# Down-projection weight combinations: how the second weight block is added into the resident weight tiles

A Trainium2 kernel in Tile, reviewed for correctness before it was run.

## The reference

~~~python
import math
import jax, jax.numpy as jnp
from jax import lax
import numpy as np
D_MODEL = 2048
BATCH = 1
SEQ = 512
DEPTH = 1
CHUNK = 64
Q_BLOCK = 128
SB_HEADS = 8
SB_HEAD_DIM = 128
D_SB = SB_HEADS * SB_HEAD_DIM
D_CONV = D_MODEL // 2
CONV_WIDTH = 31
D_FF = 4 * D_MODEL
EPS = 1e-6
IN_SPLITS = (D_SB, D_SB, D_SB, D_CONV, D_CONV, D_MODEL, D_MODEL)
D_IN = sum(IN_SPLITS)
kernel_name = "stickbreak_conformer_gated_hybrid"
def rmsnorm(x, g):
    xf = x.astype(jnp.float32)
    y = xf * lax.rsqrt(jnp.mean(xf * xf, axis=-1, keepdims=True) + EPS)
    return (y * g.astype(jnp.float32)).astype(x.dtype)
def layernorm(x, g, b):
    xf = x.astype(jnp.float32)
    mu = jnp.mean(xf, axis=-1, keepdims=True)
    var = jnp.mean(jnp.square(xf - mu), axis=-1, keepdims=True)
    y = (xf - mu) * lax.rsqrt(var + EPS)
    return (y * g.astype(jnp.float32) + b.astype(jnp.float32)).astype(x.dtype)
def stick_breaking_attention(q, k, v):
    b, s, h, dh = q.shape
    scale = 1.0 / math.sqrt(dh)
    outs = []
    for i in range(s // Q_BLOCK):
        t0, t1 = i * Q_BLOCK, (i + 1) * Q_BLOCK
        qb = q[:, t0:t1]
        kb = k[:, :t1]
        vb = v[:, :t1]
        z = jnp.einsum('bqhd,bkhd->bhqk', qb, kb).astype(jnp.float32) * scale
        tq = t0 + jnp.arange(Q_BLOCK)[:, None]
        sk = jnp.arange(t1)[None, :]
        mask = sk < tq
        log_1m = jnp.where(mask, jax.nn.log_sigmoid(-z), 0.0)
        suffix = lax.cumsum(log_1m, axis=3, reverse=True) - log_1m
        a = jnp.where(mask, jnp.exp(jax.nn.log_sigmoid(z) + suffix), 0.0)
        outs.append(jnp.einsum('bhqk,bkhd->bqhd', a.astype(vb.dtype), vb))
    return jnp.concatenate(outs, axis=1)
def causal_depthwise_conv(u, w, bias):
    c = u.shape[-1]
    y = lax.conv_general_dilated(
        u, w.reshape(CONV_WIDTH, 1, c).astype(u.dtype),
        window_strides=(1,), padding=[(CONV_WIDTH - 1, 0)],
        dimension_numbers=('NWC', 'WIO', 'NWC'), feature_group_count=c)
    return y + bias
def setup_inputs(seed: int = 0) -> dict:
    key = jax.random.key(seed)
    ks = jax.random.split(key, 17)
    L = DEPTH
    nrm = lambda k, shape, fan_in: jax.random.normal(k, shape, jnp.float32) * (fan_in ** -0.5)
    gain = lambda k, shape: 1.0 + 0.02 * jax.random.normal(k, shape, jnp.float32)
    small = lambda k, shape: 0.02 * jax.random.normal(k, shape, jnp.float32)
    return {
        "x": jax.random.normal(ks[0], (BATCH, SEQ, D_MODEL), jnp.float32),
        "g_pre_mix": gain(ks[1], (L, D_MODEL)),
        "w_in": nrm(ks[2], (L, D_MODEL, D_IN), D_MODEL),
        "b_in": small(ks[3], (L, D_IN)),
        "w_dw": nrm(ks[4], (L, CONV_WIDTH, D_CONV), CONV_WIDTH),
        "b_dw": small(ks[5], (L, D_CONV)),
        "g_conv_ln": gain(ks[6], (L, D_CONV)),
        "b_conv_ln": small(ks[7], (L, D_CONV)),
        "w_sb_out": nrm(ks[8], (L, D_SB, D_MODEL), D_SB),
        "w_conv_out": nrm(ks[9], (L, D_CONV, D_MODEL), D_CONV),
        "w_o": nrm(ks[10], (L, D_MODEL, D_MODEL), D_MODEL),
        "g_post_mix": gain(ks[11], (L, D_MODEL)),
        "g_pre_mlp": gain(ks[12], (L, D_MODEL)),
        "w_up": nrm(ks[13], (L, D_MODEL, D_FF), D_MODEL),
        "w_down": nrm(ks[14], (L, D_FF, D_MODEL), D_FF),
        "g_post_mlp": gain(ks[15], (L, D_MODEL)),
    }
def reference(x, g_pre_mix, w_in, b_in, w_dw, b_dw, g_conv_ln, b_conv_ln,
              w_sb_out, w_conv_out, w_o, g_post_mix, g_pre_mlp, w_up, w_down,
              g_post_mlp):
    b, s, _ = x.shape
    offs = np.cumsum(IN_SPLITS)[:-1].tolist()
    for l in range(DEPTH):
        h = rmsnorm(x, g_pre_mix[l])
        proj = jnp.einsum('bsd,de->bse', h, w_in[l]) + b_in[l]
        q, k, v, glu_a, glu_b, gate_sb, gate_cv = jnp.split(proj, offs, axis=-1)
        hd = (b, s, SB_HEADS, SB_HEAD_DIM)
        o_sb = stick_breaking_attention(q.reshape(hd), k.reshape(hd), v.reshape(hd))
        o_sb = jnp.einsum('bse,ed->bsd', o_sb.reshape(b, s, D_SB), w_sb_out[l])
        u = glu_a * jax.nn.sigmoid(glu_b)
        u = causal_depthwise_conv(u, w_dw[l], b_dw[l])
        u = jax.nn.silu(layernorm(u, g_conv_ln[l], b_conv_ln[l]))
        o_cv = jnp.einsum('bsc,cd->bsd', u, w_conv_out[l])
        merged = jax.nn.sigmoid(gate_sb) * o_sb + jax.nn.sigmoid(gate_cv) * o_cv
        y = jnp.einsum('bsd,de->bse', merged, w_o[l])
        x = x + rmsnorm(y, g_post_mix[l])
        h = rmsnorm(x, g_pre_mlp[l])
        f = jnp.square(jax.nn.relu(jnp.einsum('bsd,df->bsf', h, w_up[l])))
        f = jnp.einsum('bsf,fd->bsd', f, w_down[l])
        x = x + rmsnorm(f, g_post_mlp[l])
    return x
_drawn_inputs = setup_inputs
def setup_inputs(seed=0):
    import zlib
    import numpy as np
    out = dict(_drawn_inputs(seed))
    spreads = {}
    factors = {'g_pre_mix': 2.985,
     'g_conv_ln': 15.006,
     'b_conv_ln': 15.854,
     'g_post_mix': 10.698,
     'g_pre_mlp': 42.163,
     'g_post_mlp': 55.548,
     'b_in': 4.075,
     'b_dw': 5.563}
    for name, (base, spread) in spreads.items():
        noise = np.random.default_rng([zlib.crc32(name.encode()), seed]).standard_normal(out[name].shape)
        drawn = base * np.exp(spread * noise) if base else spread * noise
        out[name] = __import__('jax').numpy.asarray(drawn.astype(out[name].dtype))
    for name, factor in factors.items():
        out[name] = (out[name] * factor).astype(out[name].dtype)
    return out
~~~

## The kernel before

This version deadlocked:

~~~text
DeadlockException: Deadlock detected!
Tile raw_b00_3_1_3_17676 (needed by I-17677, InstDMACopy from kernel.py::510) is waiting for a slot of tag 'raw' of pool 'wpool' (bufs=3); all of that tag's slots are held by raw_b00_3_1_0_17622, raw_b00_3_1_1_17640, raw_b00_3_1_2_17658.
Tile tw3_1_3_17532 (needed by I-17533, InstDMACopy from kernel.py::570) is waiting for a slot of tag 's' of pool 'spool' (bufs=32); all of that tag's slots are held by f3_1_0_16394, f3_1_1_16399, f3_1_2_16404, f3_1_3_16409, f3_1_4_16414, f3_1_5_16419, f3_1_6_16424, f3_1_7_16429, f3_2_0_16578, f3_2_1_16583, f3_2_2_16588, f3_2_3_16593, f3_2_4_16598, f3_2_5_16603, f3_2_6_16608, f3_2_7_16613, f3_3_0_16762, f3_3_1_16767, f3_3_2_16772, f3_3_3_16777, f3_3_4_16782, f3_3_5_16787, f3_3_6_16792, f3_3_7_16797, fb3_0_16880, fb3_2_16889, fb3_4_16898, fb3_6_16907, g2_2_17359, tw3_1_0_17478, tw3_1_1_17496, tw [cut]
If the tiles on a line above must be live at the same time, raise bufs= for their tag or give some of them another tag.
  line 695, in kernel: with tile.TileContext(nc, schedule_with_timeline_sim=True) as tc:
~~~

~~~python
import math
from contextlib import ExitStack
import concourse.bass as bass
import concourse.tile as tile
from concourse import mybir
from concourse._compat import with_exitstack
F32 = mybir.dt.float32
F32R = mybir.dt.float32r
AF = mybir.ActivationFunctionType
ALU = mybir.AluOpType
P = 128
D = 2048
T = 512
KT = D // P
H = 8
DC = 1024
CW = 31
DFF = 8192
EPS = 1e-6
HALF = 8
AHEAD = 1000
WARM = 8
NF = DFF // P
_COLS = {}
_n = 0
for _name, _w in (
    ("g_pre", 16), ("b_q", 8), ("b_k", 8), ("b_a", 8), ("b_b", 8), ("b_gs", 16), ("b_gc", 16),
    ("w_dw", 8 * CW), ("b_dw", 8), ("g_ln", 8), ("b_ln", 8), ("g_post", 16), ("g_pre2", 16),
):
    _COLS[_name] = _n
    _n += _w
NCOL = _n
@with_exitstack
def block_kernel(ctx: ExitStack, tc: tile.TileContext, xT, w_qkgg, w_v, b_v, par, w_sb, w_cv, w_o, w_up, w_dn, g_post2, out):
    nc = tc.nc
    V, S, G, PE = nc.vector, nc.scalar, nc.gpsimd, nc.tensor
    cpool = ctx.enter_context(tc.tile_pool(name="cpool", bufs=1))
    wpool = ctx.enter_context(tc.tile_pool(name="wpool", bufs=3))
    spool = ctx.enter_context(tc.tile_pool(name="spool", bufs=32))
    rpool = ctx.enter_context(tc.tile_pool(name="rpool", bufs=18))
    psg = ctx.enter_context(tc.tile_pool(name="psg", bufs=4, space=bass.MemoryType.PSUM))
    psa = ctx.enter_context(tc.tile_pool(name="psa", bufs=4, space=bass.MemoryType.PSUM))
    def wide(name, dt=F32R):
        return spool.tile([P, 2 * T], dt, tag="s", name=name)
    def st2(name, dt=F32R):
        t = wide(name, dt)
        return t[:, :T], t[:, T:]
    def rt(name, dt=F32):
        return rpool.tile([P, T], dt, tag="r", name=name)
    def et(name, dt=F32):
        return rpool.tile([P, T], dt, tag="e", bufs=4, name=name)
    def pg(name):
        return psg.tile([P, T], F32, tag="pg", name=name)
    def pa(name):
        return psa.tile([P, T], F32, tag="pa", name=name)
    def f32(ap):
        return ap.bitcast(F32)
    def split(hi, lo, src):
        S.activation(hi, src, AF.Copy)
        V.tensor_tensor(out=lo, in0=src, in1=f32(hi), op=ALU.subtract)
    def load_w(src, name):
        with tc.high_priority(offset=AHEAD):
            raw = wpool.tile([P, HALF * P], F32, tag="raw", name=f"raw_{name}")
            nc.sync.dma_start(raw, src)
            hi = wpool.tile([P, HALF * P], F32R, tag="whi", name=f"whi_{name}")
            lo = wpool.tile([P, HALF * P], F32R, tag="wlo", name=f"wlo_{name}")
            split(hi, lo, raw)
        return hi, lo
    def mm3(ps, wh, wl, xh, xl, start, stop):
        PE.matmul(ps, lhsT=wh, rhs=xh, start=start, stop=False)
        PE.matmul(ps, lhsT=wh, rhs=xl, start=False, stop=False)
        PE.matmul(ps, lhsT=wl, rhs=xh, start=False, stop=stop)
    def strip(name, halves, X, bank=pg):
        ps = bank(f"ps_{name}")
        n = len(halves) * HALF
        for i, src in enumerate(halves):
            wh, wl = load_w(src, f"{name}_{i}")
            for k in range(HALF):
                kt = i * HALF + k
                cs = slice(k * P, (k + 1) * P)
                mm3(ps, wh[:, cs], wl[:, cs], X[kt][0], X[kt][1], kt == 0, kt == n - 1)
        return ps
    def strip_in(i, X):
        return strip(f"in{i}", [w_qkgg[i, 0], w_qkgg[i, 1]], X)
    par_sb = cpool.tile([P, NCOL], F32, name="par_sb")
    nc.scalar.dma_start(par_sb[:, :KT], par[:, :KT])
    nc.scalar.dma_start(par_sb[:, KT:], par[:, KT:])
    def col(name, i=0):
        c = _COLS[name] + i
        return par_sb[:, c:c + 1]
    cst = cpool.tile([P, P], F32, name="cst")
    V.memset(cst, 1.0)
    ones = cpool.tile([P, P], F32R, name="ones")
    V.tensor_copy(ones, cst)
    zero = rpool.tile([P, P], F32, tag="dg", bufs=3, name="zero")
    V.memset(zero, 0.0)
    never = cpool.tile([P, P], F32R, name="never")
    G.affine_select(out=never, in_=zero, compare_op=ALU.is_gt, fill=-1e30, base=0, pattern=[[1, P]], channel_multiplier=-1)
    tri = cpool.tile([P, P], F32R, name="tri")
    G.affine_select(out=tri, in_=cst, compare_op=ALU.is_gt, fill=0.0, base=0, pattern=[[-1, P]], channel_multiplier=1)
    ident = cpool.tile([P, P], F32, name="ident")
    G.affine_select(out=ident, in_=cst, compare_op=ALU.is_equal, fill=0.0, base=0, pattern=[[1, P]], channel_multiplier=-1)
    eye = cpool.tile([P, P], F32R, name="eye")
    G.affine_select(out=eye, in_=cst, compare_op=ALU.is_equal, fill=0.0, base=0, pattern=[[1, P]], channel_multiplier=-1)
    epsc = cpool.tile([P, 1], F32, name="epsc")
    V.memset(epsc, EPS)
    def rsqrt4(name, ps, n):
        w = ps.shape[-1]
        v = cpool.tile([P, w], F32, tag="rsv", bufs=2, name=f"{name}_v")
        r = cpool.tile([P, w], F32, name=f"{name}_r")
        q = cpool.tile([P, w], F32, tag="rsq", bufs=2, name=f"{name}_q")
        last = S.activation(q, ps, AF.Sqrt, scale=1.0 / n, bias=epsc)
        V.tensor_scalar(out=v, in0=ps, scalar1=1.0 / n, scalar2=EPS, op0=ALU.mult, op1=ALU.add)
        V.reciprocal(out=r, in_=q)
        V.tensor_tensor(out=q, in0=r, in1=r, op=ALU.mult)
        V.scalar_tensor_tensor(out=q, in0=q, scalar=-0.5, in1=v, op0=ALU.mult, op1=ALU.mult)
        V.scalar_tensor_tensor(out=r, in0=q, scalar=1.5, in1=r, op0=ALU.add, op1=ALU.mult)
        return r, last
    def spread(dst, c4, name):
        w = c4.shape[-1]
        ps = pa(f"{name}_sp")
        for t in range(w):
            dg = rpool.tile([P, P], F32, tag="dg", bufs=3, name=f"{name}_dg{t}")
            V.tensor_scalar(out=dg, in0=ident, scalar1=c4[:, t:t + 1], scalar2=None, op0=ALU.mult)
            PE.matmul(ps[:, t * P:(t + 1) * P], lhsT=cst, rhs=dg, start=True, stop=True)
        S.activation(dst, ps[:, :w * P], AF.Copy)
    def tokcol(srcs, name):
        w = srcs[0].shape[-1] // P
        ps = pa(f"{name}_tc")
        for t in range(w):
            for i, src in enumerate(srcs):
                PE.matmul(ps[:, 2 * t:2 * t + 2], lhsT=src[:, t * P:(t + 1) * P], rhs=cst[:, 0:2], start=(i == 0), stop=(i == len(srcs) - 1))
        return ps[:, 0:2 * w:2]
    def rms(dst, srcs, name):
        c4, last = rsqrt4(name, tokcol(srcs, name), D)
        spread(dst, c4, name)
        return c4, last
    def accum_sq(ssum, src, i, name):
        if i == 0:
            S.activation(ssum, src, AF.Square)
        else:
            sq = et(f"{name}_sq{i}")
            S.activation(sq, src, AF.Square)
            V.tensor_tensor(out=ssum, in0=ssum, in1=sq, op=ALU.add)
    S.preload_act_table_set("sqrt_and_others")
    wrm = rpool.tile([P, T], F32R, tag="r", name="wrm")
    V.tensor_scalar(out=wrm, in0=cst[:, 0:1].to_broadcast([P, T]), scalar1=0.0, scalar2=None, op0=ALU.mult)
    wps = pa("wps")
    for i in range(WARM):
        PE.matmul(wps, lhsT=wrm[:, 0:P], rhs=wrm, start=True, stop=True)
    X = []
    ssx = cpool.tile([P, T], F32, tag="stat", bufs=4, name="ssx")
    def load_x(kt):
        xr = rt(f"xr{kt}")
        nc.sync.dma_start(xr, xT[kt])
        xh, xl = st2(f"x{kt}")
        S.activation(xh, xr, AF.Identity, scale=col("g_pre", kt))
        V.scalar_tensor_tensor(out=xl, in0=xr, scalar=col("g_pre", kt), in1=f32(xh), op0=ALU.mult, op1=ALU.subtract)
        accum_sq(ssx, xr, kt, "ssx")
        X.append((xh, xl))
    def load_wv(g, j):
        raw = wpool.tile([P, 2 * T], F32, tag="raw", name=f"raw_v{g}_{j}")
        hi = wpool.tile([P, 2 * T], F32R, tag="whi", name=f"whi_v{g}_{j}")
        lo = wpool.tile([P, 2 * T], F32R, tag="wlo", name=f"wlo_v{g}_{j}")
        parts = (slice(0, T), slice(T, 2 * T)) if g == 0 and j == 0 else (slice(0, 2 * T),)
        for i, cs in enumerate(parts):
            nc.sync.dma_start(raw[:, cs], w_v[g, j][:, cs])
            split(hi[:, cs], lo[:, cs], raw[:, cs])
            if g == 0:
                load_x(2 * j + i)
        if g == 0 and len(parts) == 1:
            load_x(2 * j + 1)
        return hi, lo
    rstdq = cpool.tile([P, T], F32, tag="stat", bufs=4, name="rstdq")
    rstd1 = cpool.tile([P, T], F32, tag="stat", bufs=4, name="rstd1")
    def v_mm(pss, g, j, wh, wl):
        for kk in range(2):
            kt = 2 * j + kk
            ws = slice(kk * T, (kk + 1) * T)
            for t in range(4):
                ts_ = slice(t * P, (t + 1) * P)
                mm3(pss[t], X[kt][0][:, ts_], X[kt][1][:, ts_], wh[:, ws], wl[:, ws], kt == 0, kt == KT - 1)
    def v_out(pss, g):
        vs = []
        bv = rt(f"bv{g}")
        nc.scalar.dma_start(bv, b_v[g * T:(g + 1) * T].partition_broadcast(P))
        for t in range(4):
            tmp = et(f"vt{g}_{t}")
            V.scalar_tensor_tensor(out=tmp, in0=pss[t], scalar=rcol[:, t:t + 1], in1=bv, op0=ALU.mult, op1=ALU.add)
            vh, vl = st2(f"v{g}_{t}")
            split(vh, vl, tmp)
            vs.append((vh, vl))
        return vs
    pss0 = [pg(f"psv0_{t}") for t in range(4)]
    for j in range(KT // 2):
        wh, wl = load_wv(0, j)
        v_mm(pss0, 0, j, wh, wl)
    with tc.high_priority(offset=AHEAD):
        rcol, last = rms(rstd1, [ssx], "rms1")
    pss1 = [pa(f"psv1_{t}") for t in range(4)]
    for j in range(KT // 2):
        with tc.high_priority(offset=AHEAD):
            wh, wl = load_wv(1, j)
        v_mm(pss1, 1, j, wh, wl)
    with tc.issue_after(last.ins):
        S.preload_act_table_set("natural_log_exp_and_others")
    inv = 1.0 / math.sqrt(P)
    O = []
    V.tensor_scalar(out=rstdq, in0=rstd1, scalar1=inv, scalar2=None, op0=ALU.mult)
    bq = cpool.tile([P, H], F32, name="bq")
    V.tensor_scalar(out=bq, in0=par_sb[:, _COLS["b_q"]:_COLS["b_q"] + H], scalar1=inv, scalar2=None, op0=ALU.mult)
    def qk(i, bias, scale, name):
        ps = strip_in(i, X)
        t = et(f"t_{name}")
        V.tensor_tensor(out=t, in0=ps, in1=scale, op=ALU.mult)
        hi, lo = st2(name)
        S.activation(hi, t, AF.Identity, bias=bias)
        V.scalar_tensor_tensor(out=lo, in0=t, scalar=bias, in1=f32(hi), op0=ALU.add, op1=ALU.subtract)
        return hi, lo
    BLK = {0: (0, 0), 1: (1, 0), 2: (2, 0), 3: (1, 384)}
    WID = (512, 512, 256)
    def attention(h, q, k, vs):
        hd = slice((h % 4) * P, (h % 4 + 1) * P)
        zp = [pa(f"z{h}_{b}") for b in range(3)]
        for kb in range(4):
            b, c0 = BLK[kb]
            n = T - kb * P
            ks = slice(kb * P, (kb + 1) * P)
            mm3(zp[b][:, c0:c0 + n], k[0][:, ks], k[1][:, ks], q[0][:, kb * P:], q[1][:, kb * P:], True, False)
            PE.matmul(zp[b][:, c0:c0 + P], lhsT=eye, rhs=never, start=False, stop=True)
        z, sh, sl = [], [], []
        for b in range(3):
            w = WID[b]
            zt, lt = rt(f"zt{h}_{b}"), rt(f"lt{h}_{b}")
            S.activation(lt[:, :w], zp[b][:, :w], AF.Abs)
            S.activation(lt[:, :w], lt[:, :w], AF.Exp, scale=-1.0)
            S.activation(lt[:, :w], lt[:, :w], AF.Ln, bias=1.0)
            spt = rt(f"sp{h}_{b}")
            V.scalar_tensor_tensor(out=spt[:, :w], in0=zp[b][:, :w], scalar=0.0, in1=lt[:, :w], op0=ALU.max, op1=ALU.add)
            hi, lo = rt(f"sh{h}_{b}", F32R), rt(f"sl{h}_{b}", F32R)
            split(hi[:, :w], lo[:, :w], spt[:, :w])
            V.scalar_tensor_tensor(out=zt[:, :w], in0=zp[b][:, :w], scalar=0.0, in1=lt[:, :w], op0=ALU.min, op1=ALU.subtract)
            z.append(zt)
            sh.append(hi)
            sl.append(lo)
        ah, al = [], []
        sf = [pa(f"sf{h}_{b}") for b in range(3)]
        for b in range(3):
            w = WID[b]
            for kb in range(4):
                if BLK[kb][0] != b:
                    continue
                c0 = BLK[kb][1]
                n = T - kb * P
                todo = [(tri, kb, c0, n)]
                for k2 in range(kb + 1, 4):
                    todo.append((ones, k2, c0 + (k2 - kb) * P, T - k2 * P))
                todo = [(m, src, o, nn) for m, k2, o, nn in todo for src in ((sh, k2), (sl, k2))]
                for i, (m, (src, k2), o, nn) in enumerate(todo):
                    b2, c2 = BLK[k2]
                    PE.matmul(sf[b][:, o:o + nn], lhsT=m, rhs=src[b2][:, c2:c2 + nn], start=(i == 0), stop=(i == len(todo) - 1))
            V.tensor_tensor(out=z[b][:, :w], in0=z[b][:, :w], in1=sf[b][:, :w], op=ALU.subtract)
            e_ = S.activation(z[b][:, :w], z[b][:, :w], AF.Exp)
            hi, lo = rt(f"ah{h}_{b}", F32R), rt(f"al{h}_{b}", F32R)
            split(hi[:, :w], lo[:, :w], z[b][:, :w])
            ah.append(hi)
            al.append(lo)
        po = pa(f"po{h}")
        for kb in range(4):
            b, c0 = BLK[kb]
            n = T - kb * P
            mm3(po[:, kb * P:], vs[kb][0][:, hd], vs[kb][1][:, hd], ah[b][:, c0:c0 + n], al[b][:, c0:c0 + n], kb == 0, kb == 3)
        oh, ol = st2(f"o{h}")
        split(oh, ol, po)
        O.append((oh, ol))
        return e_
    vs0 = v_out(pss0, 0)
    vs1 = v_out(pss1, 1)
    for h in range(H):
        vs = vs0 if h < 4 else vs1
        q = qk(h, bq[:, h:h + 1], rstdq, f"q{h}")
        k = qk(8 + h, col("b_k", h), rstd1, f"k{h}")
        with tc.high_priority(offset=2 * AHEAD):
            last_exp = attention(h, q, k, vs)
    def gated(ps, bias, name):
        t = et(f"gt_{name}")
        V.tensor_tensor(out=t, in0=ps, in1=rstd1, op=ALU.mult)
        gated.last = S.activation(t, t, AF.Sigmoid, bias=bias)
        return t
    s1 = cpool.tile([P, T], F32, tag="stat", bufs=4, name="s1")
    s2 = cpool.tile([P, T], F32, tag="stat", bufs=4, name="s2")
    ACC = []
    bg = []
    def conv(c, u, acc):
        V.tensor_scalar(out=acc, in0=u, scalar1=col("w_dw", c * CW + CW - 1), scalar2=col("b_dw", c), op0=ALU.mult, op1=ALU.add)
        for j in range(CW - 1):
            sft = CW - 1 - j
            V.scalar_tensor_tensor(out=acc[:, sft:], in0=u[:, :T - sft], scalar=col("w_dw", c * CW + j), in1=acc[:, sft:], op0=ALU.mult, op1=ALU.add)
            yield
        if c == 0:
            V.tensor_copy(s1, acc)
        else:
            V.tensor_tensor(out=s1, in0=s1, in1=acc, op=ALU.add)
        yield
    def glu(c):
        psx = strip_in(16 + c, X)
        u = rt(f"u{c}")
        V.tensor_tensor(out=u, in0=psx, in1=rstd1, op=ALU.mult)
        psb = strip_in(24 + c, X)
        if c < 2:
            with tc.issue_after(last_exp.ins):
                sg = gated(psb, col("b_b", c), f"glu{c}")
        else:
            sg = gated(psb, col("b_b", c), f"glu{c}")
        V.scalar_tensor_tensor(out=u, in0=u, scalar=col("b_a", c), in1=sg, op0=ALU.add, op1=ALU.mult)
        acc = rt(f"acc{c}")
        ACC.append(acc)
        bg.append(conv(c, u, acc))
    def drain(n):
        while n > 0 and bg:
            try:
                next(bg[0])
                n -= 1
            except StopIteration:
                bg.pop(0)
    for c in range(8):
        glu(c)
        drain(14)
    SW = []
    def swish():
        mu = cpool.tile([P, T], F32, tag="stat", bufs=4, name="mu")
        mu4 = cpool.tile([P, 4], F32, name="mu4")
        V.tensor_scalar(out=mu4, in0=tokcol([s1], "lnm"), scalar1=1.0 / DC, scalar2=None, op0=ALU.mult)
        spread(mu, mu4, "lnm")
        yield
        for c in range(8):
            V.tensor_tensor(out=ACC[c], in0=ACC[c], in1=mu, op=ALU.subtract)
            accum_sq(s2, ACC[c], c, "lnv")
            yield
            yield
        rl4, _ = rsqrt4("lnr", tokcol([s2], "lnv"), DC)
        spread(mu, rl4, "lnr")
        yield
        for c in range(8):
            V.tensor_tensor(out=ACC[c], in0=ACC[c], in1=mu, op=ALU.mult)
            sg = rt(f"lsg{c}")
            S.activation(sg, ACC[c], AF.Sigmoid, scale=col("g_ln", c), bias=col("b_ln", c))
            S.activation(ACC[c], ACC[c], AF.Identity, scale=col("g_ln", c), bias=col("b_ln", c))
            yield
            V.tensor_tensor(out=sg, in0=sg, in1=ACC[c], op=ALU.mult)
            SW.append(sg)
            yield
    bg.append(swish())
    M = []
    for e in range(KT):
        ps = strip_in(32 + e, X)
        sg = gated(ps, col("b_gs", e), f"gs{e}")
        po = strip(f"sb{e}", [w_sb[e]], O)
        if e % 2 == 0:
            mm = st2(f"m{e}", F32)
        m = mm[e % 2]
        V.tensor_tensor(out=m, in0=po, in1=sg, op=ALU.mult)
        M.append(m)
        drain(14)
    drain(1000)
    U = []
    for c in range(8):
        uh, ul = st2(f"u{c}")
        split(uh, ul, SW[c])
        U.append((uh, ul))
    LEAD = 3
    sgs = {}
    for e in range(KT + LEAD):
        if e < KT:
            ps = strip_in(48 + e, X)
            sgs[e] = gated(ps, col("b_gc", e), f"gc{e}")
            if e == KT - 1:
                with tc.issue_after(gated.last.ins):
                    S.preload_act_table_set("sqrt_and_others")
        if e < LEAD:
            continue
        e -= LEAD
        sg = sgs.pop(e)
        po = strip(f"cv{e}", [w_cv[e]], U)
        V.tensor_tensor(out=sg, in0=po, in1=sg, op=ALU.mult)
        V.tensor_tensor(out=M[e], in0=M[e], in1=sg, op=ALU.add)
    MG = []
    for e in range(KT):
        mh, ml = st2(f"mg{e}")
        split(mh, ml, M[e])
        MG.append((mh, ml))
    def load_s(halves, name):
        w = []
        for i, src in enumerate(halves):
            raw = wpool.tile([P, HALF * P], F32, tag="raw", name=f"raw_{name}_{i}")
            nc.sync.dma_start(raw, src)
            for j in range(2):
                hi, lo = st2(f"w_{name}_{i}{j}")
                split(hi, lo, raw[:, j * T:(j + 1) * T])
                w += [(hi, lo, slice(k * P, (k + 1) * P)) for k in range(4)]
        return w
    ssy = cpool.tile([P, T], F32, tag="stat", bufs=4, name="ssy")
    Y = []
    WUP = {}
    for e in range(KT):
        if e in (6, 8):
            f = (e - 6) // 2
            WUP[f] = load_s([w_up[f, 0], w_up[f, 1]], f"up{f}")
        ps = strip(f"o{e}", [w_o[e, 0], w_o[e, 1]], MG)
        if e % 2 == 0:
            yy = st2(f"y{e}", F32)
        y = yy[e % 2]
        if e < KT - 1:
            accum_sq(ssy, ps, e, "ssy")
        else:
            sql = et("ssy_sql")
            S.activation(sql, ps, AF.Square)
        S.activation(y, ps, AF.Copy)
        Y.append(y)
    rstdy = cpool.tile([P, T], F32, tag="stat", bufs=4, name="rstdy")
    rms(rstdy, [ssy, sql], "rmsy")
    ss1 = cpool.tile([P, T], F32, tag="stat", bufs=4, name="ss1")
    X1, HG = [], []
    for e in range(KT):
        x1 = rt(f"x1_{e}")
        nc.sync.dma_start(x1, xT[e])
        X1.append(x1)
        HG.append(st2(f"h{e}"))
    with tc.manual_schedule(engines={mybir.EngineType.DVE}):
        for i in range(KT + 3):
            if i < KT:
                V.scalar_tensor_tensor(out=Y[i], in0=Y[i], scalar=col("g_post", i), in1=rstdy, op0=ALU.mult, op1=ALU.mult)
            if 0 <= i - 1 < KT:
                e = i - 1
                V.tensor_tensor(out=X1[e], in0=X1[e], in1=Y[e], op=ALU.add)
                S.activation(HG[e][0], X1[e], AF.Identity, scale=col("g_pre2", e))
            if 0 <= i - 3 < KT:
                e = i - 3
                V.scalar_tensor_tensor(out=HG[e][1], in0=X1[e], scalar=col("g_pre2", e), in1=f32(HG[e][0]), op0=ALU.mult, op1=ALU.subtract)
    FIRST = 3
    psu = [pg(f"ps_up{f}") for f in range(FIRST)]
    f = FIRST - 1
    WUP[f] = []
    for i in range(2):
        wh, wl = load_w(w_up[f, i], f"up{f}_{i}")
        WUP[f] += [(wh, wl, slice(k * P, (k + 1) * P)) for k in range(HALF)]
    for kt in range(KT):
        for f in range(FIRST):
            wh, wl, cs = WUP[f][kt]
            mm3(psu[f], wh[:, cs], wl[:, cs], HG[kt][0], HG[kt][1], kt == 0, kt == KT - 1)
    for e in range(KT):
        accum_sq(ss1, X1[e], e, "ss1")
    rstd2 = cpool.tile([P, T], F32, tag="stat", bufs=4, name="rstd2")
    with tc.high_priority(offset=AHEAD):
        rms(rstd2, [ss1], "rms2")
    HT = T // 2
    dpool = ctx.enter_context(tc.tile_pool(name="dpool", bufs=1, space=bass.MemoryType.DRAM))
    x1T = [dpool.tile([P, D], F32, name=f"x1T{t}") for t in range(4)]
    dF = [dpool.tile([P, 7 * HT], F32, name=f"dF{i}") for i in range(NF // 2)]
    for t in range(4):
        for g in range(4):
            ps = pa(f"xt{t}_{g}")
            for j in range(4):
                PE.transpose(ps[:, j * P:(j + 1) * P], X1[4 * g + j][:, t * P:(t + 1) * P], ident)
            xt = et(f"xt{t}_{g}")
            S.activation(xt, ps, AF.Copy)
            nc.sync.dma_start(x1T[t][:, g * T:(g + 1) * T], xt)
    def up_pair(i):
        FF = wide(f"f{i}", F32)
        F = [FF[:, :T], FF[:, T:]]
        for n, f in enumerate((2 * i, 2 * i + 1)):
            ps = psu[f] if f < FIRST else strip(f"up{f}", [w_up[f, 0], w_up[f, 1]], HG, pa if f == 4 else pg)
            r = et(f"fr{f}")
            V.scalar_tensor_tensor(out=r, in0=ps, scalar=0.0, in1=rstd2, op0=ALU.max, op1=ALU.mult)
            S.activation(F[n], r, AF.Square)
        a11, a21, a12, a22 = F[0][:, :HT], F[0][:, HT:], F[1][:, :HT], F[1][:, HT:]
        sw = wide(f"sw{i}", F32)
        s3, s4, s1_, s2_ = [sw[:, n * HT:(n + 1) * HT] for n in range(4)]
        V.tensor_tensor(out=s1_, in0=a22, in1=a21, op=ALU.subtract)
        V.tensor_tensor(out=s3, in0=a11, in1=a21, op=ALU.subtract)
        V.scalar_tensor_tensor(out=s2_, in0=s1_, scalar=-1.0, in1=a11, op0=ALU.mult, op1=ALU.subtract)
        V.scalar_tensor_tensor(out=s4, in0=a12, scalar=-1.0, in1=s2_, op0=ALU.mult, op1=ALU.subtract)
        nc.sync.dma_start(dF[i][:, 0:4 * HT], sw)
        nc.sync.dma_start(dF[i][:, 4 * HT:5 * HT], a11)
        nc.sync.dma_start(dF[i][:, 5 * HT:7 * HT], F[1])
    for i in range(NF // 2):
        up_pair(i)
    KC = 8
    NK = NF // (2 * KC)
    NE = D // (2 * T)
    FORM = {}
    def forms(c, step):
        c0, w = {1: (0, 2 * HT), 2: (3 * HT, 2 * HT), 3: (5 * HT, 2 * HT), 4: (2 * HT, HT)}[step]
        names = {1: ("s3", "s4"), 2: ("s2", "a11"), 3: ("a12", "a22"), 4: ("s1",)}[step]
        for k in range(KC):
            raw = et(f"fraw{c}_{step}_{k}")
            nc.sync.dma_start(raw[:, :w], dF[c * KC + k][:, c0:c0 + w])
            if step < 4:
                hi, lo = st2(f"f{c}_{step}_{k}")
                split(hi, lo, raw)
            else:
                if k % 2 == 0:
                    both = wide(f"fb{c}_{k}")
                hi, lo = [both[:, (2 * (k % 2) + n) * HT:(2 * (k % 2) + n + 1) * HT] for n in range(2)]
                split(hi, lo, raw[:, :HT])
            for n, name in enumerate(names):
                FORM[name, k] = (hi[:, n * HT:(n + 1) * HT], lo[:, n * HT:(n + 1) * HT])
    def wraw(c, e, i, j, m, tag):
        raw = wpool.tile([P, 2 * T], F32, tag="raw", name=f"raw_{tag}{c}_{e}_{m}")
        nc.sync.dma_start(raw, w_dn[c, e, i, j, m])
        return raw
    def grow(t, c, e, i, j, m):
        nc.gpsimd.dma_start(t, w_dn[c, e, i, j, m], accum_op=ALU.add)
    def wsplit(src, name):
        hi = wpool.tile([P, 2 * T], F32R, tag="whi", name=f"whi_{name}")
        lo = wpool.tile([P, 2 * T], F32R, tag="wlo", name=f"wlo_{name}")
        split(hi, lo, src)
        return hi, lo
    def product(m, banks, name, w, start):
        for k2 in range(2):
            k = 2 * m + k2
            ws = slice(k2 * T, (k2 + 1) * T)
            (ah, al), (wh, wl) = FORM[name, k], w
            for t in range(2):
                ts_ = slice(t * P, (t + 1) * P)
                for n, (a, b) in enumerate(((ah, wh), (ah, wl), (al, wh))):
                    PE.matmul(banks[t], lhsT=a[:, ts_], rhs=b[:, ws], start=start and k == 0 and n == 0, stop=k == KC - 1 and n == 2, skip_group_check=True)
    def add(dst, src, sign=ALU.add, first=False):
        if first:
            S.activation(dst, src, AF.Copy)
        else:
            V.tensor_tensor(out=dst, in0=dst, in1=src, op=sign)
    spare = [cpool.tile([P, T], F32, tag="stat", bufs=4, name=f"acc_s{i}") for i in range(2)]
    def acc(name, i):
        return spare.pop() if i >= 18 else rt(name)
    ACC = {}
    ssp = cpool.tile([P, 16], F32, name="ssp")
    g2 = []
    xt = {}
    def square(t, n, src):
        junk = et(f"junk{t}_{n}")
        S.activation(junk, src, AF.Square, accum_out=ssp[:, 4 * t + n:4 * t + n + 1])
    def gain(src, n):
        G.tensor_tensor(out=src, in0=src, in1=g2[n], op=ALU.mult)
    with tc.high_priority(offset=AHEAD):
        for step in range(1, 5):
            forms(0, step)
    for c in range(NK):
        last = c == NK - 1
        for e in range(NE):
            if c == 0:
                for n, name in enumerate(("c", "u", "x", "y", "z")):
                    for t in range(2):
                        ACC[name, e, t] = acc(f"acc_{name}{e}{t}", 10 * e + 2 * n + t)
            A = {name: [ACC[name, e, t] for t in range(2)] for name in "cuxyz"}
            one, two = (pg, pa) if e % 2 == 0 else (pa, pg)
            px, py = [one(f"px{c}_{e}_{t}") for t in range(2)], [one(f"py{c}_{e}_{t}") for t in range(2)]
            pb, pu = [two(f"pb{c}_{e}_{t}") for t in range(2)], [two(f"pu{c}_{e}_{t}") for t in range(2)]
            more = e == NE - 1 and not last
            tag = f"{c}_{e}"
            TW = []
            def run(banks, name, src, start, ahead=AHEAD):
                for m in range(4):
                    with tc.high_priority(offset=ahead):
                        w = wsplit(src(m), f"{name}_{tag}_{m}")
                    product(m, banks, name, w, start)
            def base(m):
                with tc.high_priority(offset=AHEAD):
                    TW.append(wide(f"tw{tag}_{m}", F32))
                    nc.sync.dma_start(TW[m], w_dn[c, e, 1, 1, m])
                return TW[m]
            def grown(i, j):
                def src(m):
                    grow(TW[m], c, e, i, j, m)
                    return TW[m]
                return src
            def plain(i, j):
                return lambda m: wraw(c, e, i, j, m, f"b{i}{j}_")
            def last_sum(m):
                raw = wraw(c, e, 0, 1, m, "t1_")
                grow(raw, c, e, 0, 0, m)
                return raw
            run(px, "s4", base, True)
            run(py, "s3", grown(0, 1), True)
            with tc.high_priority(offset=2 * AHEAD):
                for t in range(2):
                    add(A["z"][t], py[t], first=c == 0)
                    add(A["z"][t], px[t], ALU.subtract)
            if more:
                with tc.high_priority(offset=AHEAD):
                    forms(c + 1, 1)
            run(pb, "a11", plain(0, 0), True)
            run(pu, "s2", grown(0, 0), True)
            with tc.high_priority(offset=2 * AHEAD):
                for t in range(2):
                    add(A["u"][t], pb[t], first=c == 0)
                    add(A["u"][t], pu[t])
                    if last:
                        for name, by in (("x", "u"), ("y", "u"), ("z", "x")):
                            V.tensor_tensor(out=A[name][t], in0=A[name][t], in1=A[by][t], op=ALU.add)
            if more:
                with tc.high_priority(offset=AHEAD):
                    forms(c + 1, 2)
            run(pb, "a12", plain(1, 0), False)
            run(py, "a22", grown(1, 0), False)
            if last and not g2:
                for n in range(4):
                    if n % 2 == 0:
                        gg = st2(f"g2_{n}", F32)
                    g2.append(gg[n % 2])
                    nc.sync.dma_start(g2[n], g_post2[n * T:(n + 1) * T].partition_broadcast(P))
            with tc.high_priority(offset=2 * AHEAD):
                for t in range(2):
                    add(A["c"][t], pb[t], first=c == 0)
                    add(A["y"][t], py[t], first=c == 0)
                    if last:
                        square(t, 2 * e, A["c"][t])
                        square(2 + t, 2 * e, A["y"][t])
                        gain(A["c"][t], 2 * e)
                        gain(A["y"][t], 2 * e)
            if more:
                with tc.high_priority(offset=AHEAD):
                    forms(c + 1, 3)
            run(px, "s1", last_sum, False)
            if last and e == NE - 1:
                for t in range(4):
                    for n in range(4):
                        if n % 2 == 0:
                            xx = st2(f"x1t{t}_{n}", F32)
                        xt[t, n] = xx[n % 2]
                        nc.sync.dma_start(xt[t, n], x1T[t][:, n * T:(n + 1) * T])
            with tc.high_priority(offset=2 * AHEAD):
                for t in range(2):
                    add(A["x"][t], px[t], first=c == 0)
                    if last:
                        square(t, 2 * e + 1, A["x"][t])
                        add(A["z"][t], px[t])
                        square(2 + t, 2 * e + 1, A["z"][t])
                        if e < NE - 1:
                            gain(A["x"][t], 2 * e + 1)
                            gain(A["z"][t], 2 * e + 1)
            if more:
                with tc.high_priority(offset=AHEAD):
                    forms(c + 1, 4)
    for t in (0, 2, 1, 3):
        ss = cpool.tile([P, 1], F32, name=f"ss3_{t}")
        V.tensor_reduce(out=ss, in_=ssp[:, 4 * t:4 * t + 4], op=ALU.add, axis=mybir.AxisListType.X)
        r, _ = rsqrt4(f"rms3{t}", ss, D)
        rn = cpool.tile([P, 1], F32, name=f"rn3_{t}")
        V.tensor_scalar(out=rn, in0=r, scalar1=-1.0, scalar2=None, op0=ALU.mult)
        for n in range(4):
            a = ACC[("cx" if t < 2 else "yz")[n % 2], n // 2, t % 2]
            if n < 3:
                V.scalar_tensor_tensor(out=a, in0=a, scalar=(r, rn)[n % 2], in1=xt[t, n], op0=ALU.mult, op1=ALU.add)
            else:
                V.scalar_tensor_tensor(out=a, in0=a, scalar=rn, in1=g2[n], op0=ALU.mult, op1=ALU.mult)
                V.tensor_tensor(out=a, in0=a, in1=xt[t, n], op=ALU.add)
            nc.sync.dma_start(out[t * P:(t + 1) * P, n * T:(n + 1) * T], a)
def kernel(x, g_pre_mix, w_in, b_in, w_dw, b_dw, g_conv_ln, b_conv_ln, w_sb_out, w_conv_out, w_o, g_post_mix, g_pre_mlp, w_up, w_down, g_post_mlp):
    import numpy as np
    import concourse.bacc as bacc
    from concourse.bass_utils import run_bass_kernel_spmd
    c_ = np.ascontiguousarray
    def cols(v):
        return np.asarray(v).reshape(-1, P).T
    def strips(w):
        w = np.asarray(w)
        k, e = w.shape
        return c_(w.reshape(k // (HALF * P), HALF, P, e // P, P).transpose(3, 0, 2, 1, 4)).reshape(e // P, k // (HALF * P), P, HALF * P)
    win = np.asarray(w_in)[0]
    bin_ = np.asarray(b_in)[0]
    par = {
        "g_pre": cols(g_pre_mix), "b_q": cols(bin_[0:1024]), "b_k": cols(bin_[1024:2048]),
        "b_a": cols(bin_[3072:4096]), "b_b": cols(bin_[4096:5120]), "b_gs": cols(bin_[5120:7168]), "b_gc": cols(bin_[7168:9216]),
        "w_dw": np.asarray(w_dw)[0].reshape(CW, 8, P).transpose(2, 1, 0).reshape(P, 8 * CW), "b_dw": cols(b_dw),
        "g_ln": cols(g_conv_ln), "b_ln": cols(b_conv_ln), "g_post": cols(g_post_mix), "g_pre2": cols(g_pre_mlp),
    }
    wv = win[:, 2048:3072].reshape(8, 2, P, 2, T).transpose(3, 0, 2, 1, 4)
    arrays = {
        "xT": c_(np.asarray(x)[0].T).reshape(KT, P, T),
        "w_qkgg": strips(np.concatenate([win[:, 0:2048], win[:, 3072:]], axis=1)),
        "w_v": c_(wv).reshape(2, 8, P, 2 * T),
        "b_v": c_(bin_[2048:3072]),
        "par": c_(np.concatenate([par[n] for n in _COLS], axis=1)),
        "w_sb": strips(np.asarray(w_sb_out)[0])[:, 0],
        "w_cv": strips(np.asarray(w_conv_out)[0])[:, 0],
        "w_o": strips(np.asarray(w_o)[0]),
        "w_up": strips(np.asarray(w_up)[0]),
        "w_dn": c_(np.asarray(w_down)[0].reshape(NF // 16, 4, 2, 2, P, 2, 2, T).transpose(0, 5, 3, 6, 1, 4, 2, 7)).reshape(NF // 16, 2, 2, 2, 4, P, 2 * T),
        "g_post2": c_(np.asarray(g_post_mlp).reshape(-1)),
    }
    nc = bacc.Bacc("TRN2", target_bir_lowering=False, num_devices=1, dynamic_dma_scratch_size=1024)
    aps = {n: nc.dram_tensor(n, a.shape, mybir.dt.from_np(a.dtype), kind="ExternalInput").ap() for n, a in arrays.items()}
    out = nc.dram_tensor("out", (T, D), F32, kind="ExternalOutput").ap()
    with tile.TileContext(nc, schedule_with_timeline_sim=True) as tc:
        block_kernel(tc, out=out, **aps)
    r = run_bass_kernel_spmd(nc, [arrays], core_ids=[0])
    return np.asarray(r.results[0]["out"]).reshape(1, T, D)
~~~

## The change

The down projection uses a seven-product block scheme whose weight operands are running sums of quarter blocks of `w_dn`. The new `grow` forms each sum on chip: it loads the next block into a `raw` staging tile with a plain DMA on the sync queue, then adds it into the resident tile with a VectorE `tensor_tensor`. This replaces the accumulating DMA issued from GpSimd. The products, the order of the sums and the banks stay as they were.

~~~diff
--- before.py
+++ after.py
@@ -509,9 +509,9 @@
         raw = wpool.tile([P, 2 * T], F32, tag="raw", name=f"raw_{tag}{c}_{e}_{m}")
         nc.sync.dma_start(raw, w_dn[c, e, i, j, m])
         return raw
     def grow(t, c, e, i, j, m):
-        nc.gpsimd.dma_start(t, w_dn[c, e, i, j, m], accum_op=ALU.add)
+        V.tensor_tensor(out=t, in0=t, in1=wraw(c, e, i, j, m, f"g{i}{j}_"), op=ALU.add)
     def wsplit(src, name):
         hi = wpool.tile([P, 2 * T], F32R, tag="whi", name=f"whi_{name}")
         lo = wpool.tile([P, 2 * T], F32R, tag="wlo", name=f"wlo_{name}")
         split(hi, lo, src)
~~~

## The check

The check is the build for the chip, then a run in the instruction-level simulator with its race detector on. The run must end, and the outputs must be finite and agree with the reference within bounds. The ways it can end:

A. it passes
B. a data race: two accesses to the same memory (SBUF, PSUM or DRAM) that nothing orders, a PSUM bank conflict among them
C. a semaphore race: a wait that different increments can meet, or an increment or clear that is not ordered with a wait and can change what the wait sees
D. deadlock or hang: instructions wait on each other for ever, whether the build finds the cycle, the simulator stops, or the run times out
E. NaN or inf turns up in an output or on the way
F. wrong values: finite, but they differ from the reference by more than the check allows
G. a read of memory that was never written or still holds another tile's data, or an access out of bounds
H. the build refuses the kernel: no space, an operand or instruction that the hardware rules do not allow, or a check of the builder such as low-precision accumulation
I. the chip stops the program with an error

## The review, before the run

**What changed.** `grow` now allocates a `raw` tile through `wraw` and runs `V.tensor_tensor(out=t, in0=t, in1=wraw(...))`. The `TW` tiles, the forms, `g2` and every `bufs=` stay as they were. The earlier version deadlocked, so the first question is whether the cycle went through the accumulating DMA.

**Least trusted place: tag `s` of `spool`, 32 slots, at c=3, e=1.** Live tiles there:
- `forms(3, 1..3)` write 8 tiles each through `st2`: 24.
- `forms(3, 4)` writes one `wide` per two k: 4, making 28. Every form is still needed at e=1.
- `g2_2` holds g2[2] and g2[3]. It is written at c=3, e=0 under `if last and not g2`, and g2[3] is read in the closing loop. That makes 29. `g2_0` can go, because its last `gain` is at e=0.
- `TW` gets four tiles from `base`. Each is grown three times in place, up to `run(py, "a22", grown(1, 0), False)`, so all four live together. That makes 33.

33 is more than 32. The old message shows the same set: 28 forms, `g2_2` and three `tw3_1` tiles hold the slots, and `tw3_1_3` waits.

**Can a slot come free in time?** The earliest forms to die are `f3_1_k`, which carry both s3 and s4. Their last reads are the `s3` products.
- Those products need the `whi`/`wlo` tiles of `run(py, "s3", ...)`. Tiles of one tag are first written in code order, so these come after `whi_s4_3_1_3`.
- That tile is split from `TW[3]`, which has no slot.
- So `TW[3]` waits for `f3_1_*`, which wait for the s3 products, which wait for `whi_s4_3_1_3`, which waits for `TW[3]`.

The cycle contains no `grow`. VectorE may add `raw_g01` into `TW[0..2]` early, but this frees no `s` slot because `t` is updated in place. Priority does not help either: `g2_2` is first written before `tw3_1_0` in code order.

**Why earlier trips survive.** For c=0..2 and at c=3, e=0 the count is 28 + 4 = 32, which just fits. At e=1 with `more`, each `forms(c + 1, step)` comes after the products that free the old step. `g2_0` and `g2_2` take slots after the a22 splits release the `TW` tiles of e=0.

**The new `raw` traffic (bufs=3).**
- In `grown`, one `raw` tile lives from its DMA to its add.
- In `last_sum`, two live together: the `t1_` tile and the `g00` tile. That fits in three.
- In the stuck state `raw_g01_3_1_3` waits for `TW[3]`, with later `raw_b00` tiles queued behind it. This is a consequence of the `s` shortage.

**Checked and safe.**
- Operands of the add: all F32, SBUF, [128, 1024], start partition 0. The output equals in0 exactly, so the elementwise overlap is harmless.
- Order: split, add, then next split on `TW[m]` are tracked tile accesses.
- Sums: base (1,1), then (0,1), (0,0) and (1,0); `last_sum` is (0,1)+(0,0). These are the same values as before.
- `raw_g00_c_e_m` is used as a name by both `grown(0,0)` and `last_sum`. Names get a serial suffix, as the message shows.
- PSUM: no change. px/py and pb/pu take two banks each from `pg` and `pa`, four per pool.
- SBUF space: no pool grew, and the earlier version got as far as scheduling.

**Conclusion.** The change removes the SWDGE accumulate but leaves the demand of 33 tiles on 32 slots. The build should again report a deadlock, with `tw3_1_3` waiting on tag `s`.

A 3%, B 0.5%, C 0.5%, D 94%, E 0.3%, F 0.7%, G 0.3%, H 0.5%, I 0.2%

Forecast: D

## The result

The version deadlocked.

~~~text
DeadlockException: Deadlock detected!
Tile tw3_1_3_17756 (needed by I-17757, InstDMACopy from kernel.py::570) is waiting for a slot of tag 's' of pool 'spool' (bufs=32); all of that tag's slots are held by f3_1_0_16562, f3_1_1_16567, f3_1_2_16572, f3_1_3_16577, f3_1_4_16582, f3_1_5_16587, f3_1_6_16592, f3_1_7_16597, f3_2_0_16754, f3_2_1_16759, f3_2_2_16764, f3_2_3_16769, f3_2_4_16774, f3_2_5_16779, f3_2_6_16784, f3_2_7_16789, f3_3_0_16946, f3_3_1_16951, f3_3_2_16956, f3_3_3_16961, f3_3_4_16966, f3_3_5_16971, f3_3_6_16976, f3_3_7_16981, fb3_0_17072, fb3_2_17081, fb3_4_17090, fb3_6_17099, g2_2_17575, tw3_1_0_17702, tw3_1_1_17720, tw [cut]
Tile raw_b00_3_1_2_17890 (needed by I-17891, InstDMACopy from kernel.py::510) is waiting for a slot of tag 'raw' of pool 'wpool' (bufs=3); all of that tag's slots are held by raw_b00_3_1_0_17854, raw_b00_3_1_1_17872, raw_g01_3_1_3_17831.
If the tiles on a line above must be live at the same time, raise bufs= for their tag or give some of them another tag.
  line 695, in kernel: with tile.TileContext(nc, schedule_with_timeline_sim=True) as tc:
~~~

## The repair

A later version passed the same check. Against the failing version:

~~~diff
--- before.py
+++ after.py
@@ -589,6 +589,16 @@
             if more:
                 with tc.high_priority(offset=AHEAD):
                     forms(c + 1, 1)
+            if last and e == NE - 1:
+                for n in range(4):
+                    if n % 2 == 0:
+                        gg = st2(f"g2_{n}", F32)
+                    g2.append(gg[n % 2])
+                    nc.sync.dma_start(g2[n], g_post2[n * T:(n + 1) * T].partition_broadcast(P))
+                for n in range(2):
+                    for t in range(2):
+                        gain(ACC["cx"[n], 0, t], n)
+                        gain(ACC["yz"[n], 0, t], n)
             run(pb, "a11", plain(0, 0), True)
             run(pu, "s2", grown(0, 0), True)
             with tc.high_priority(offset=2 * AHEAD):
@@ -603,12 +613,6 @@
                     forms(c + 1, 2)
             run(pb, "a12", plain(1, 0), False)
             run(py, "a22", grown(1, 0), False)
-            if last and not g2:
-                for n in range(4):
-                    if n % 2 == 0:
-                        gg = st2(f"g2_{n}", F32)
-                    g2.append(gg[n % 2])
-                    nc.sync.dma_start(g2[n], g_post2[n * T:(n + 1) * T].partition_broadcast(P))
             with tc.high_priority(offset=2 * AHEAD):
                 for t in range(2):
                     add(A["c"][t], pb[t], first=c == 0)
@@ -616,8 +620,9 @@
                     if last:
                         square(t, 2 * e, A["c"][t])
                         square(2 + t, 2 * e, A["y"][t])
-                        gain(A["c"][t], 2 * e)
-                        gain(A["y"][t], 2 * e)
+                        if e == NE - 1:
+                            gain(A["c"][t], 2 * e)
+                            gain(A["y"][t], 2 * e)
             if more:
                 with tc.high_priority(offset=AHEAD):
                     forms(c + 1, 3)
@@ -636,9 +641,6 @@
                         square(t, 2 * e + 1, A["x"][t])
                         add(A["z"][t], px[t])
                         square(2 + t, 2 * e + 1, A["z"][t])
-                        if e < NE - 1:
-                            gain(A["x"][t], 2 * e + 1)
-                            gain(A["z"][t], 2 * e + 1)
             if more:
                 with tc.high_priority(offset=AHEAD):
                     forms(c + 1, 4)
~~~

## Which parts matter

Each of these was run through the same check:

- only the part of the repair at lines 606 to 611 (from `if last and not g2:`) of the failing version: was refused by the build ("IndexError: list index out of range /   line 690, in kernel: block_kernel(tc, out=out, **aps) /   line 613, in block_kernel: gain(A["c"][t], 2 * e)")
- the repair without its part at lines 592 to 592 (from `run(pb, "a11", plain(0, 0), True)`) of the failing version: was refused by the build ("IndexError: list index out of range /   line 688, in kernel: block_kernel(tc, out=out, **aps) /   line 614, in block_kernel: gain(A["c"][t], 2 * e)")
- the repair without its part at lines 619 to 620 (from `gain(A["c"][t], 2 * e)`) of the failing version: was refused by the build ("IndexError: list index out of range /   line 697, in kernel: block_kernel(tc, out=out, **aps) /   line 623, in block_kernel: gain(A["c"][t], 2 * e)")
- the repair without its part at lines 639 to 641 (from `if e < NE - 1:`) of the failing version: was refused by the build ("IndexError: list index out of range /   line 701, in kernel: block_kernel(tc, out=out, **aps) /   line 645, in block_kernel: gain(A["x"][t], 2 * e + 1)")
- only the part of the repair at lines 592 to 592 (from `run(pb, "a11", plain(0, 0), True)`) of the failing version: deadlocked, as before
- only the part of the repair at lines 619 to 620 (from `gain(A["c"][t], 2 * e)`) of the failing version: deadlocked, as before

## Why

**The fault.** Tag `s` of `spool` has 32 slots. At c=3, e=1 the code needs 33 of them at once.

- `forms(3, 1)`, `forms(3, 2)` and `forms(3, 3)` each write 8 tiles, 24 in all. `forms(3, 4)` writes one `wide` per two k, which adds 4 and makes 28.
- `g2_2` is written at c=3, e=0 under `if last and not g2`, after the a22 run. It holds g2[2] and g2[3]. The first is read by `gain` at e=1 and the second in the closing loop. That makes 29.
- `run(px, "s4", base, True)` writes four `TW` tiles. They are grown in place until the a22 run, so all four are live together. That makes 33.

`g2_0` does not count. Its last `gain` is at e=0, and it is absent from the holders. The message prints 28 form tiles, `g2_2`, `tw3_1_0`, `tw3_1_1` and a cut entry starting `tw`. With bufs=32, that entry can be read as `tw3_1_2`.

**Order.** The forms and `g2_2` are first written before the waiter `tw3_1_3`, and so are the three earlier `tw3_1` tiles. Each is read for the last time after it. The first forms due to be released are `f3_1_*`, whose last readers are the s3 products of `run(py, "s3", grown(0, 1), True)`. Those products need `whi`/`wlo` tiles that come after the pair for s4, m=3, because tiles of one tag are first written in code order. That s4 pair is split from `TW[3]`. So `tw3_1_3` waits for `f3_1_*`, their release waits for the s3 products, and these wait for `tw3_1_3`. The message does not print the `whi` link; it follows from the code.

The `raw` line is a consequence. `raw_g01_3_1_3` holds a slot because its add needs `TW[3]`. `raw_b00_3_1_0` and `raw_b00_3_1_1` hold the other two, since their splits come later in `whi` order.

**The change under review** replaced the accumulating DMA in `grow`. It neither caused nor touched the shortage: both versions stop on `tw3_1_3` with the same kinds of holders. It only altered which tiles fill `raw`, and the repair leaves the new `grow` alone.

**What removes it.** The repair takes the `g2` allocation out of e=0 and puts it at e=1, after the s3 run. When `tw3_1_3` is first written the demand is now 28 + 4 = 32. By the time `g2_0` and `g2_2` are written, the s3 products can have released the eight `f3_1` slots. This is a cure: the extra live tile is gone from the tight spot. No slot is spare there, however.

**The other parts** move the e=0 gains to where `g2` exists. The new block applies n=0 and n=1 to the e=0 accumulators, after their squares.

- Removing the old block alone gave an `IndexError` in `gain(A["c"][t], 2 * e)`.
- The repair without the new block, without the guard on the c/y gains, or without the deletion of the x/z gains at e=0, each gave an `IndexError`.
- The new block alone, or the guard alone, deadlocked as before.

So both partial versions that kept the e=0 allocation still deadlocked, the versions without it that lacked another part stopped at an `IndexError` before scheduling, and the whole repair passed; the rest of the repair keeps the code legal and the gains complete.

**Not settled.** The repair with the old e=0 allocation kept, the repair with the accumulating DMA restored, and bufs=33 with its SBUF cost were not run.

## On a chip

The build raises the exception while closing the `TileContext`, so no program exists to run on a chip. The slot cycle is in the code itself and is more than a checker's objection, but nothing shown says how it would look on hardware.

## The review in hindsight

The review was right, in both the letter and the cause. The deciding step was the census of tag `s` at c=3, e=1: "33 is more than 32". It counted `g2_2` as live through the closing loop and dropped `g2_0`. It then asked whether any slot could come free, and followed `whi` order from the s3 products back to `TW[3]`. It also compared the stuck set with the old message and saw that `grow` was not in the cycle.

One small imprecision concerns `raw`: "with later `raw_b00` tiles queued behind it". In the message, `raw_g01_3_1_3` already holds a slot and only its add waits. `raw_b00_3_1_0` and `raw_b00_3_1_1` hold the other two slots, and `raw_b00_3_1_2` is the one that waits. This does not affect the forecast.

## What to carry to other kernels

When a change answers a deadlock over slots, count the live tiles of the reported tag at the reported trip again, and check that the change lowers that count, adds slots or breaks the cycle. Here the accumulating DMA was replaced, but the 33 tiles on 32 slots remained. Look for a tile written early and read much later, such as a gain vector loaded one trip ahead. Moving its first write past the point where other tiles release their slots can cure the shortage without raising `bufs`; every reader that stood before the new place must then move after it.
